# A change to a kernel

A Trainium2 kernel in Tile. Each change is traced through the code before it is run; then its result is given, and at the end why.

## The inputs

From the reference program:

~~~python
D_MODEL = 1024
BATCH = 1
SEQ = 512
DEPTH = 2
CTX_LEN = 256
GRID_W = 64
Q_BLOCK = 128
ROPE_THETA = 10000.0
EPS = 1e-6
F_GROUPS = 4
F_GROUP_DIM = 128
F_WIDTH = F_GROUPS * F_GROUP_DIM
MLA_HEADS = 8
MLA_Q_RANK = 256
MLA_KV_RANK = 256
MLA_NOPE_DIM = 64
MLA_ROPE_DIM = 32
MLA_QK_DIM = MLA_NOPE_DIM + MLA_ROPE_DIM
MLA_V_DIM = 64
MLA_WIDTH = MLA_HEADS * MLA_V_DIM
GQA_HEADS = 8
GQA_KV_HEADS = 2
GQA_GROUP = GQA_HEADS // GQA_KV_HEADS
GQA_HEAD_DIM = 64
GQA_WIDTH = GQA_HEADS * GQA_HEAD_DIM
GQA_KV_WIDTH = GQA_KV_HEADS * GQA_HEAD_DIM
N_BRANCHES = 3
D_FF = 4 * D_MODEL
N_MOD = 6
KV_COLS = MLA_KV_RANK + MLA_ROPE_DIM + 2 * GQA_KV_WIDTH
KV_SPLITS = (MLA_KV_RANK, MLA_KV_RANK + MLA_ROPE_DIM, MLA_KV_RANK + MLA_ROPE_DIM + GQA_KV_WIDTH)
REST_SPLITS = (F_WIDTH, F_WIDTH + MLA_Q_RANK, F_WIDTH + MLA_Q_RANK + GQA_WIDTH)
IN_COLS = KV_COLS + F_WIDTH + MLA_Q_RANK + GQA_WIDTH + N_BRANCHES * D_MODEL
kernel_name = "hybrid_fourier_mla_gqa_dit_prefix"
def setup_inputs(seed: int = 0) -> dict:
    key = jax.random.key(seed)
    ks = iter(jax.random.split(key, 32))
    def nrm(shape, scale):
        return jax.random.normal(next(ks), shape, jnp.float32) * scale
    def gain(shape):
        return 1.0 + nrm(shape, 0.02)
    L, D = DEPTH, D_MODEL
    beta = (8.0 * DEPTH) ** -0.25
    return {
        "x": nrm((BATCH, SEQ, D), 1.0),
        "c": nrm((BATCH, D), 1.0),
        "ctx": nrm((BATCH, CTX_LEN, D), 1.0),
        "c_ctx": nrm((D,), 1.0),
        "w_ada": nrm((L, D, N_MOD * D), 0.5 * D ** -0.5),
        "b_ada": nrm((L, N_MOD * D), 0.01),
        "w_in": nrm((L, D, IN_COLS), D ** -0.5),
        "b_gate": nrm((L, N_BRANCHES * D), 0.01),
        "mla_q_g": gain((L, MLA_Q_RANK)),
        "mla_kv_g": gain((L, MLA_KV_RANK)),
        "w_uq": nrm((L, MLA_Q_RANK, MLA_HEADS * MLA_QK_DIM), MLA_Q_RANK ** -0.5),
        "w_uk": nrm((L, MLA_KV_RANK, MLA_HEADS * MLA_NOPE_DIM), MLA_KV_RANK ** -0.5),
        "w_uv": nrm((L, MLA_KV_RANK, MLA_HEADS * MLA_V_DIM), MLA_KV_RANK ** -0.5),
        "gqa_q_g": gain((L, GQA_HEAD_DIM)),
        "gqa_k_g": gain((L, GQA_HEAD_DIM)),
        "w_fo": nrm((L, F_WIDTH, D), F_WIDTH ** -0.5),
        "w_mo": nrm((L, MLA_WIDTH, D), MLA_WIDTH ** -0.5),
        "w_go": nrm((L, GQA_WIDTH, D), GQA_WIDTH ** -0.5),
        "w_o": nrm((L, D, D), beta * D ** -0.5),
        "ln1_g": gain((L, D)),
        "ln1_b": nrm((L, D), 0.02),
        "w1": nrm((L, D, D_FF), D ** -0.5),
        "w2": nrm((L, D_FF, D), beta * D_FF ** -0.5),
        "ln2_g": gain((L, D)),
        "ln2_b": nrm((L, D), 0.02),
    }
def setup_inputs(seed=0):
    import zlib
    import numpy as np
    out = dict(_drawn_inputs(seed))
    spreads = {}
    factors = {'ctx': 8.0,
     'c_ctx': 5.103,
     'b_ada': 6.855,
     'b_gate': 8.0,
     'mla_q_g': 8.0,
     'mla_kv_g': 8.0,
     'w_uq': 8.0,
     'w_uk': 8.0,
     'w_uv': 2.696,
     'gqa_q_g': 8.0,
     'gqa_k_g': 8.0,
     'w_go': 2.734}
    for name, (base, spread) in spreads.items():
        noise = np.random.default_rng([zlib.crc32(name.encode()), seed]).standard_normal(out[name].shape)
        drawn = base * np.exp(spread * noise) if base else spread * noise
        out[name] = __import__('jax').numpy.asarray(drawn.astype(out[name].dtype))
    for name, factor in factors.items():
        out[name] = (out[name] * factor).astype(out[name].dtype)
    return out
~~~

## The kernel

This version passes the check below. Parts that the changes do not touch are left out, as marked.

~~~python
import itertools
import math
from contextlib import ExitStack
import numpy as np
import concourse.bass as bass
import concourse.tile as tile
from concourse import mybir
F32 = mybir.dt.float32
F32R = mybir.dt.float32r
AF = mybir.ActivationFunctionType
ALU = mybir.AluOpType
AXX = mybir.AxisListType.X
# ... lines 13 to 78 left out
    def at(self, part, k, sl=slice(None)):
# ... lines 80 to 84 left out
class Build:
# ... lines 86 to 91 left out
    def pool(self, es, name, bufs=1, space=None, side=None):
# ... lines 93 to 125 left out
    def two(self):
        return self.t(self.ps, [128, 2, 512], "two", bufs=2)
# ... lines 128 to 139 left out
    def unitsB(self, view, k0, nk, colpieces, scale=None, ahead=False):
# ... lines 141 to 143 left out
        for g in range(0, nk, kper):
# ... lines 145 to 151 left out
            if scale is not None:
                self.nc.gpsimd.tensor_tensor(r, r, scale.unsqueeze(1).to_broadcast([128, n, ncol]), op=ALU.mult)
# ... lines 154 to 190 left out
    def neg_mean(self, mu, rs):
        nb = self.t(self.sm, [128, 1], "nb", bufs=2)
        self.nc.vector.scalar_tensor_tensor(nb, mu, -1.0, rs, op0=ALU.mult, op1=ALU.mult)
        return nb
    def modulate(self, x, pool, cols, act, sl, quick, sums=None):
        nc = self.nc
        xn = self.t(pool, [128, D], "xn", bufs=2)
        if sums is None:
            mu, rs = self.ln_stats(x)
            nb = self.neg_mean(mu, rs)
        else:
            nm = self.t(self.sm, [128, 1], "nm", bufs=3)
            nc.vector.tensor_scalar_mul(nm, sums, -1.0 / (32 * D))
            rs = self.t(self.sm, [128, 1], "rs", bufs=3)
            nc.scalar.activation(xn, x, AF.Square, bias=nm, scale=1.0 / 32, accum_out=rs)
            nc.vector.tensor_scalar_add(rs, rs, EPS)
            nc.gpsimd.tensor_tensor(rs, rs, self.mhalf[:, 0:1], op=ALU.pow)
            nb = self.t(self.sm, [128, 1], "nb", bufs=2)
            nc.vector.scalar_tensor_tensor(nb, nm, 32.0, rs, op0=ALU.mult, op1=ALU.mult)
        yield
        nc.scalar.activation(xn, x, AF.Identity, bias=nb, scale=rs)
        yield
        if quick:
            ps = [self.two()[:, 0] for _ in range(2)]
        else:
            ps = self.two()
            ps = [ps[:, e] for e in range(2)]
        src = lambda j: ps[j // 4][:, (j % 4) * 128:(j % 4 + 1) * 128]
        for j in range(8):
            nc.tensor.transpose(src(j), xn[:, j * 128:(j + 1) * 128], self.ident)
        if quick:
            hs = [self.t(pool, [128, 4, 128], "h", bufs=2) for e in range(2)]
            for j in range(4):
                nc.vector.tensor_scalar(hs[1][:, j], src(4 + j), cols[:, 0, 4 + j:5 + j], cols[:, 1, 4 + j:5 + j], op0=ALU.mult, op1=ALU.add)
                nc.scalar.activation(hs[0][:, j], src(j), AF.Identity, bias=cols[:, 1, j:j + 1], scale=cols[:, 0, j:j + 1])
            hs = [(0, 4, hs[0]), (4, 8, hs[1])]
        else:
            h = self.t(pool, [128, 8, 128], "h", bufs=2)
            for j in range(8):
                nc.scalar.activation(h[:, j], src(j), AF.Identity, bias=cols[:, 1, j:j + 1], scale=cols[:, 0, j:j + 1])
            hs = [(0, 8, h)]
        yield
        for (k0, k1, hi), (_, _, lo) in zip(act.cols(0, sl), act.cols(1, sl)):
            for h0, h1, h in hs:
                a, b = max(h0, k0), min(h1, k1)
                if a >= b:
                    continue
                s, d = slice(a - h0, b - h0), slice(a - k0, b - k0)
                nc.scalar.copy(hi[:, d], h[:, s])
                (nc.vector if quick else nc.gpsimd).tensor_tensor(lo[:, d], h[:, s], hi[:, d].bitcast(F32), op=ALU.subtract)
    def skew(self, starts, start, newest=False, fill=iter(()), at=0):
        live = []
        i = r = 0
        while i < len(starts) or live:
            if i < len(starts) and r >= starts[i]:
                live.append(start(i))
                i += 1
            for g in live[::-1] if newest else list(live):
                if next(g, self) is self:
                    live.remove(g)
            if r >= at:
                next(fill, None)
            r += 1
    def silu(self):
        nc, A = self.nc, self.A
        cc = self.t(self.sm, [128, 2, 8], "cc", bufs=1)
        nc.sync.dma_start(cc[:, 0, :], A["c"][0].rearrange("(k p) -> p k", p=128))
        nc.scalar.dma_start(cc[:, 1, :], A["c_ctx"].rearrange("(k p) -> p k", p=128))
        s = self.t(self.sm, [128, 2, 8], "silu", bufs=1)
        nc.scalar.activation(s, cc, AF.Tanh, scale=0.5)
        nc.gpsimd.tensor_scalar_mul(cc, cc, 0.5)
        nc.vector.scalar_tensor_tensor(s, s, 1.0, cc, op0=ALU.add, op1=ALU.mult)
        self.s = s
    def start(self, hT):
        nc, A = self.nc, self.A
        with ExitStack() as es:
            lp = self.pool(es, "p1", side="right")
            self.silu()
            nc.scalar.dma_start(self.ident, A["ident"])
            xs = [self.t(lp, [128, D], "x", bufs=6) for _ in range(6)]
            bc = self.t(lp, [128, 2, 8], "bc")
            nc.scalar.dma_start(bc, A["b_ada"][0, 0:2048].rearrange("(u k p) -> p u k", p=128, u=2))
            sf = self.t(lp, [4, 2, 128], "self")
            nc.scalar.dma_start(sf, A["sel"])
            xT = [self.block([128, 8, 384], F32, small=True) for _ in range(2)]
            ada = self.w("w_ada", 0)
# ... lines 277 to 283 stand in the diff
                        w = ws[p, u, g] = self.t(lp, [128, 4, 256], "ada", bufs=self.NA)
                        c = u * D + p * 256
                        nc.sync.dma_start(w, ada[:, 4 * g:4 * g + 4, c:c + 256])
            def load_f(p):
                fs[p] = self.raw([(slice(None), F[:, 2 * p:2 * p + 2, OFF_F:OFF_CQ])], [128, 2, 512])
            def split_f(p):
                hi, lo = self.split(fs[p], [128, 2, 512])
                fs[p] = [(hi[:, k], lo[:, k]) for k in range(2)]
            def load_x(i):
                nc.sync.dma_start(xs[i], self.xrow(0, i))
            def sums(p, ps):
                rows_ps[p] = ps
                for u in range(2):
                    if (p, u) in self.ADAV:
                        continue
                    for g in range(2):
                        for k in range(4):
                            nc.tensor.matmul(ps[:2, u * 256:(u + 1) * 256], self.s[:, :, 4 * g + k], ws[p, u, g][:, k], start=(g == 0 and k == 0), stop=(g == 1 and k == 3))
                        yield
            def sums_v(p):
                for u in range(2):
                    if (p, u) not in self.ADAV:
                        continue
                    acc = accs[p, u] = [self.t(lp, [128, 256], f"macc{s}", bufs=2) for s in range(2)]
                    for k in range(8):
                        w = ws[p, u, k // 4][:, k % 4]
                        for s in range(2):
                            sc = self.s[:, s, k:k + 1]
                            if k == 0:
                                nc.vector.tensor_scalar_mul(acc[s], w, sc)
                            else:
                                nc.vector.scalar_tensor_tensor(acc[s], w, sc, acc[s], op0=ALU.mult, op1=ALU.add)
                        if k % 2:
                            yield
            def columns(p):
                v = [(p, u) in self.ADAV for u in range(2)]
                if not all(v):
                    r = self.t(lp, [2, 512], "mrow0", bufs=2)
                    c = slice(256 if v[0] else 0, 256 if v[1] else 512)
                    nc.vector.tensor_copy(r[:, c], rows_ps[p][:2, c])
                for u in range(2):
                    for e in range(2):
                        if v[u]:
                            for s in range(2):
                                nc.tensor.matmul(cols[:, s, u, 2 * p + e:2 * p + e + 1], accs[p, u][s][:, e * 128:(e + 1) * 128], self.onef, start=True, stop=True)
                            continue
                        o = u * 256 + e * 128
                        nc.tensor.matmul(cols[:, :, u, 2 * p + e], r[:, o:o + 128], self.ident[:2, :2], start=True, stop=True)
                k = slice(2 * p, 2 * p + 2)
                for s in range(2):
                    dst = self.mc[0][0][s]
                    nc.vector.tensor_add(dst[:, 1, k], cols[:, s, 0, k], bc[:, 0, k])
                    nc.vector.scalar_tensor_tensor(dst[:, 0, k], cols[:, s, 1, k], 1.0, bc[:, 1, k], op0=ALU.add, op1=ALU.add)
            def stats(i):
                ln[i] = self.ln_stats(xs[i])
            def norm(i):
                mu, rs = ln[i]
                nc.scalar.activation(xs[i], xs[i], AF.Identity, bias=self.neg_mean(mu, rs), scale=rs)
            def turn(i):
                ps = turned[i] = self.two()
                for j in range(8):
                    nc.tensor.transpose(ps[:, j // 4, (j % 4) * 128:(j % 4 + 1) * 128], xs[i][:, j * 128:(j + 1) * 128], self.ident)
            def keep(i):
                h, o = divmod(i, 3)
                nc.scalar.copy(xT[h][:, :, o * 128:(o + 1) * 128], turned[i].rearrange("p a (b c) -> p (a b) c", b=4))
            def mod(p, h):
                for j in (2 * p, 2 * p + 1):
                    v = self.t(lp, [128, 384], "h", bufs=4)
                    hi, lo = hT[h].at(0, j), hT[h].at(1, j)
                    for a, b, s in ((0, 384, 0),) if h == 0 else ((0, 128, 0), (128, 384, 1)):
# ... lines 354 to 360 stand in the diff
                    j = 2 * p + e
                    for i in range(3):
                        ts = self.where(i)[1]
                        x = [hT[h].at(q, j, ts) for q in range(2)]
                        for o, (a, b) in enumerate(((0, 0), (0, 1), (1, 0))):
                            nc.tensor.matmul(pre[3 * h + i], x[a], fs[p][e][b], start=(j == 0 and o == 0), stop=(j == 7 and o == 2))
            def all_of(g):
                for _ in g:
# ... lines 369 to 377 stand in the diff
            next(a)
            stats(0)
            stats(1)
            norm(0)
            next(a)
            turn(0)
            stats(2)
            norm(1)
            keep(0)
            next(a)
            turn(1)
            norm(2)
# ... lines 390 to 445 stand in the diff
            split_f(3)
            columns(3)
            mod(3, 0)
            products(2, 1)
            mod(3, 1)
            products(3, 0)
            products(3, 1)
            nc.vector.tensor_copy(self.sel, sf)
            nc.vector.tensor_copy(self.identr, self.ident)
        return pre
    def mod_chunk(self, l, q, streams, pool):
        nc, A = self.nc, self.A
        view = self.w("w_ada", l)
        acc = [self.t(pool, [128, 512], f"macc{s}", bufs=1) for s in range(streams)]
        for g in range(4):
            r = self.raw([(slice(None), view[:, 2 * g:2 * g + 2, q * 512:(q + 1) * 512])], [128, 2, 512])
            for k in range(2):
                for s in range(streams):
                    sc = self.s[:, s, 2 * g + k:2 * g + k + 1]
                    if g == 0 and k == 0:
                        nc.vector.tensor_scalar_mul(acc[s], r[:, k, :], sc)
                    else:
                        nc.vector.scalar_tensor_tensor(acc[s], r[:, k, :], sc, acc[s], op0=ALU.mult, op1=ALU.add)
            yield
        hl = [self.split(acc[s], [128, 512]) for s in range(streams)]
        b = self.raw([(slice(None), A["b_ada"][l, q * 512:(q + 1) * 512].unsqueeze(0))], [1, 512])
        yield
        for s in range(streams):
            ps = self.bank()
            self.chain(ps[:1, :], [(self.one[:, 0:1], x) for x in hl[s]])
            r = acc[s][0:1, :]
            nc.vector.tensor_add(r, ps[:1, :], b)
            nc.sync.dma_start(self.mods[l][s][q * 512:(q + 1) * 512].unsqueeze(0), r)
        yield
    def mod_chunks(self, l, qs, pool):
        for q, streams in qs:
            yield from self.mod_chunk(l, q, streams, pool)
    def load_cols(self, l, sub, s):
        nc = self.nc
        o = 3 * sub * D
        dst = self.mc[l][sub][s]
        m = self.mods[l][s]
        nc.sync.dma_start(dst[:, 1, :], m[o:o + D].rearrange("(k p) -> p k", p=128))
        nc.sync.dma_start(dst[:, 0, :], m[o + D:o + 2 * D].rearrange("(k p) -> p k", p=128))
        nc.vector.tensor_scalar_add(dst[:, 0, :], dst[:, 0, :], 1.0)
    def cfg(self, l):
        self.l = l
        if l == 0:
            self.T, self.NB, self.NH, self.NT = TALL, 384, 2, 6
        else:
            self.T, self.NB, self.NH, self.NT = SEQ, 512, 1, 4
        self.TPH = self.NB // 128
    def block(self, shape, dt=F32R, small=False):
        return self.t(self.hbB if small else self.hbA, shape, "hbB" if small else "hbA", dt)
    def where(self, i):
        h, o = divmod(i, self.TPH)
        return h, slice(o * 128, (o + 1) * 128)
    def halves(self):
        return [(h, slice(h * self.NB, (h + 1) * self.NB)) for h in range(self.NH)]
    def tile_list(self):
        return list(range(self.NT)) + ([4, 5] if self.l else [])
    def xrow(self, l, i):
        if l == 0:
            return self.A["x"][0, i * 128:(i + 1) * 128, :] if i < 4 else self.A["ctx"][0, (i - 4) * 128:(i - 3) * 128, :]
        return self.xs[i]
    def fourier(self, l, pre):
        nc, A = self.nc, self.A
        T = self.T
        W = 388 if l == 0 else 258
        with ExitStack() as es:
            fp = self.pool(es, f"f{l}", side="right")
            cd = self.t(fp, [128, 2, 256], "cd", F32R)
            cs = self.t(fp, [128, 2, 2, 2, 258], "cs", F32R)
            r = self.raw([(slice(None), A["dft_d"])], [128, 256])
            raws = [(cd, r)]
            for e in range(2):
                raws.append((cs[:, :, e], self.raw([(slice(None), A["dft_s"][:, e])], [128, 2, 258])))
            us = []
            for t in range(2):
                u = self.block([128, 2, 3 if l == 0 else 2, 512], small=True)
                p, q = (pre[t], pre[t + 2]) if l == 0 else pre[2 * t:2 * t + 2]
                x = self.t(fp, [128, 512], "fx", bufs=2)
                nc.scalar.copy(x, p)
                for e, op in enumerate((ALU.add, ALU.subtract)):
# ... lines 530 to 533 left out
                if l == 0:
                    self.split_to(u[:, 0, 2], u[:, 1, 2], pre[4 + t])
# ... lines 536 to 553 left out
            def group(g):
                ps = self.two()
# ... lines 556 to 565 left out
                pb, pa = self.bank(), self.bank()
                for v, p in ((1, pb), (0, pa)):
# ... lines 568 to 570 left out
                nc.scalar.copy(sb, pb[:, :W])
                f = self.t(fp, [128, T], "f", bufs=2)
                for n, o in ((SEQ, 0), (CTX, 258))[:2 if l == 0 else 1]:
                    m = n // 2
                    z = o and SEQ
                    nc.vector.tensor_sub(f[:, z:z + m + 1], pa[:, o:o + m + 1], sb[:, o:o + m + 1])
                    nc.vector.tensor_add(f[:, z + n - 1:z + m:-1], pa[:, o + 1:o + m], sb[:, o + 1:o + m])
                nc.sync.dma_start(self.oT[l][0][g], f)
            self.skew(range(4), group, newest=True)
    def small_proj(self, l, hT, es_mla, es_gqa):
# ... lines 581 to 592 left out
        with ExitStack() as es:
            tp = self.pool(es, f"sp{l}")
            def rope_tables(nm, scale):
# ... lines 596 to 602 left out
                nc.vector.tensor_tensor(tab[:, 0], rt[:, 0], gb(0, 64), op=ALU.mult)
                nc.vector.tensor_tensor(tab[:, 1, :, 0:32], rt[:, 1, :, 0:32], gb(32, 64), op=ALU.mult)
                nc.vector.tensor_tensor(tab[:, 1, :, 32:64], rt[:, 1, :, 32:64], gb(0, 32), op=ALU.mult)
# ... lines 606 to 612 left out
            def norm(src, ms):
                n = self.t(tp, [128, 256], "cn", bufs=2)
                nc.scalar.activation(n, src, AF.Identity, bias=0.0, scale=ms)
                return n
            def normT(n, gain, dst, i):
# ... lines 618 to 621 left out
                for c in range(2):
                    pc = p[:, c * 128:(c + 1) * 128]
                    nc.scalar.activation(dst[:, c, 0, s], pc, AF.Identity, bias=0.0, scale=gain[:, c:c + 1])
                    nc.vector.scalar_tensor_tensor(dst[:, c, 1, s], pc, gain[:, c:c + 1], dst[:, c, 0, s].bitcast(F32), op0=ALU.mult, op1=ALU.subtract)
# ... lines 626 to 629 left out
            def rope(pool_tag, kn, nh, cos, sin, i, bufs):
# ... lines 631 to 633 left out
                nc.gpsimd.tensor_tensor(a, kn, bc(cos, 0, 64), op=ALU.mult)
                nc.vector.tensor_tensor(b[:, :, 0:32], kn[:, :, 32:64], bc(sin, 0, 32), op=ALU.mult)
                nc.vector.tensor_tensor(b[:, :, 32:64], kn[:, :, 0:32], bc(sin, 32, 64), op=ALU.mult)
# ... lines 637 to 645 left out
            def ckv(units, tab, i):
# ... lines 647 to 650 left out
                n = norm(ps[:, 0:256], ms)
                return lambda: normT(n, kvg, ckvT, i)
            def kgvg(units, tab, i):
# ... lines 654 to 664 left out
                nc.vector.tensor_tensor(kn, ps[:, 32:160].rearrange("p (h d) -> p h d", h=2), ms.unsqueeze(2).to_broadcast([128, 2, 64]), op=ALU.mult)
                if i < 4:
                    a = self.t(tp, [128, 32], "kra", bufs=1)
                    b = self.t(tp, [128, 32], "krb", bufs=1)
                    nc.gpsimd.tensor_tensor(a, x, rk[:, 0, i, :], op=ALU.mult)
                    nc.gpsimd.tensor_tensor(b[:, 0:16], x[:, 16:32], rk[:, 1, i, 0:16], op=ALU.mult)
                    nc.gpsimd.tensor_tensor(b[:, 16:32], x[:, 0:16], rk[:, 1, i, 16:32], op=ALU.mult)
                    nc.gpsimd.tensor_tensor(x, a, b, op=ALU.add)
# ... lines 673 to 675 left out
                for e in range(2):
                    nc.gpsimd.tensor_tensor(kk[:, :, e, :], a, b, op=ALU.add)
# ... lines 678 to 686 left out
            def cq(units, tab, i):
# ... lines 688 to 691 left out
                n = norm(ps[:, 0:256], ms)
                return lambda: normT(n, qg, cqT, i)
            def queries(g):
                def f(units, tab, i):
# ... lines 696 to 700 left out
                    nc.vector.tensor_reduce(ms, sq, axis=AXX, op=ALU.add)
                    self.rstd(ms, 4)
                    kn = self.t(tp, [128, 4, 64], "qn", bufs=1)
                    nc.vector.tensor_tensor(kn, psv, ms.unsqueeze(2).to_broadcast([128, 4, 64]), op=ALU.mult)
# ... lines 705 to 738 left out
    def gates(self, l, hT, tp):
# ... lines 740 to 753 left out
        for j, unit, h, sl in order():
# ... lines 755 to 759 left out
            next(mods, None)
# ... lines 761 to 763 left out
    def interleave(self, a, na, b, nb):
        done = 0
        for i in range(na):
            next(a, None)
            while done * na < (i + 1) * nb:
                next(b, None)
# ... lines 770 to 772 left out
    def score_steps(self, hd):
# ... lines 774 to 776 left out
        def lat(i):
            ps = self.two()
# ... lines 779 to 784 left out
        def ctx():
            ps = self.two()
# ... lines 787 to 840 left out
    def branch_out(self, l, pool, b):
# ... lines 842 to 859 left out
        for h, sl in self.halves():
            o = rows(sl)
            for j in range(8):
# ... lines 863 to 877 left out
                nc.vector.scalar_tensor_tensor(g, g, 1.0, ps[:, :NB], op0=ALU.add, op1=ALU.mult)
                if b:
                    nc.gpsimd.tensor_tensor(g, g, y, op=ALU.add)
                store = lambda j=j, sl=sl, g=g: nc.sync.dma_start((self.yG if b else self.yF)[l][j][:, sl], g)
        store()
    def paced(self, gen, num, den):
        n = 0
        while True:
            n += num
            while n >= den:
                n -= den
                next(gen, None)
            yield
    def run_heads(self, heads, fill, then=None):
# ... lines 892 to 895 left out
        for n in range(len(heads) + 1):
# ... lines 897 to 904 left out
            while T or V or S:
# ... lines 906 to 908 left out
                next(fill, None)
                if not prev:
                    next(fill, None)
# ... lines 912 to 920 left out
    def normalise(self, l, branch, grp, rs, pairs):
# ... lines 922 to 924 left out
        p = self.two().rearrange("p a b -> p (a b)")
# ... lines 926 to 932 left out
        for q in range(2):
            pb = self.two()
            for h, sl in self.halves():
                self.chain(pb[:, h, :self.NB], [(self.sel[:, q, :], rr[h][0]), (self.sel[:, q, :], rr[h][1])])
            o = pairs[q]
            ov = o.rearrange("p (a b) -> p a b", a=self.NH)
            nc.vector.tensor_tensor(ov, ov, pb[:, :self.NH, :self.NB], op=ALU.mult)
# ... lines 940 to 960 left out
    def head(self, l, branch, grp, g, qf, kf, vf, prep):
# ... lines 962 to 964 left out
        class Head(dict):
            def __missing__(hd, key):
# ... lines 967 to 988 left out
    def mla(self, l, ap, fill):
        nc, A = self.nc, self.A
        T, NT, NB = self.T, self.NT, self.NB
        with ExitStack() as es:
# ... lines 993 to 1011 left out
            def prep(h):
# ... lines 1013 to 1027 left out
                for hf, s in self.halves():
# ... lines 1029 to 1034 left out
                    nc.vector.tensor_tensor(qs, ps[:, :NB], tq[:, e, s], op=ALU.mult)
# ... lines 1036 to 1050 left out
    def merge(self, l):
        nc, A = self.nc, self.A
        T, NB = self.T, self.NB
        M = [Act(*[self.block([128, 8, NB], small=(l == 0 and h == 1)) for _ in range(2)]) for h in range(self.NH)]
        with ExitStack() as es:
            tp = self.pool(es, f"mt{l}", side="right")
            gen = self.unitsM("w_mo", l)
            for jp in range(0, 8, 2):
                hi, lo = gen.next()
                for e in range(2):
# ... lines 1061 to 1065 left out
                    for h, sl in self.halves():
# ... lines 1067 to 1072 left out
                        nc.vector.scalar_tensor_tensor(g[:, sl], g[:, sl], 1.0, ps[:, :NB], op0=ALU.add, op1=ALU.mult)
# ... lines 1074 to 1076 left out
                        nc.vector.scalar_tensor_tensor(ml, y[:, sl], 0.5, mh.bitcast(F32), op0=ALU.mult, op1=ALU.subtract)
        return M
    def unitsM(self, name, l):
        b = self
        view = self.w(name, l)
        class G:
            j = 0
            def next(s):
                c = slice(s.j * 256, (s.j + 1) * 256)
                s.j += 1
                r = b.raw([(slice(None), view[:, :, c])], [128, 4, 256])
                return b.split(r, [128, 4, 256])
# ... lines 1089 to 1093 left out
    def ln_affine(self, x, g, b, st, spread=False, sums=None):
        nc = self.nc
        mu, rs = self.ln_stats(x, st)
        nc.vector.scalar_tensor_tensor(x, x, mu, g, op0=ALU.subtract, op1=ALU.mult)
        yield
        if spread:
            nc.scalar.activation(x, x, AF.Identity, bias=0.0, scale=rs)
            nc.gpsimd.tensor_tensor(x, x, b, op=ALU.add)
        elif sums is not None:
            nc.vector.scalar_tensor_tensor(x, x, rs, b, op0=ALU.mult, op1=ALU.add, accum_out=sums)
        else:
            for c in (slice(0, 512), slice(512, 1024)):
                nc.vector.scalar_tensor_tensor(x[:, c], x[:, c], rs, b[:, c], op0=ALU.mult, op1=ALU.add)
    def sums(self, on):
        return self.t(self.sm, [128, 1], "sums", bufs=3) if on else None
# ... lines 1109 to 1114 left out
    def out_proj(self, l, M, rp, lp):
# ... lines 1116 to 1124 left out
        pre = []
# ... lines 1126 to 1140 left out
        def part(i, ch):
# ... lines 1142 to 1151 left out
            nc.vector.tensor_tensor(r[:, c], ps, gms[-1][:, c], op=ALU.mult)
            nc.vector.scalar_tensor_tensor(r[:, c], xh, ALPHA, r[:, c], op0=ALU.mult, op1=ALU.add)
            self.half_stats(r, sts[i], ch)
        def tile(i):
# ... lines 1156 to 1166 left out
            sums = self.sums(i in self.MO)
            yield from self.ln_affine(r, g1, b1, sts[i], sums=sums)
# ... lines 1169 to 1172 left out
            yield from self.modulate(r, lp, self.mc[l][1][0 if i < 4 else 1], hT[h], ts, i == NT - 1, sums)
        def first():
            for unit in self.early:
                ps = self.bank()
                self.chain(ps[:, :n], self.termsA(unit, hT[0], slice(0, n)))
                pre.append(ps)
# ... lines 1179 to 1184 left out
        return hT, pre
    def mlp(self, l, hT, pre, rp, lq):
# ... lines 1187 to 1199 left out
        for g in range(NGRP):
# ... lines 1201 to 1204 left out
            def w1(j, unit, h, n0, n, ps=None):
# ... lines 1206 to 1210 left out
                nc.vector.scalar_tensor_tensor(a[:, :n], ps[:, :n], 0.0, a[:, :n], op0=ALU.max, op1=ALU.mult)
                self.split_to(U[h][:, j, 0, n0:n0 + n], U[h][:, j, 1, n0:n0 + n], a[:, :n])
                if g:
                    next(mods, None)
            if g == 0:
                us = self.early
                for h, n0, n in [(h, 0, NB) for h in range(2)] if self.NH == 2 else [(0, 0, 256), (0, 256, 256)]:
                    for j, unit in enumerate(us):
                        w1(j, unit, h, n0, n, pre.pop(0) if pre else None)
                for j, unit in enumerate(self.unitsA(v1, len(us) * 128, gcf - len(us)), len(us)):
                    for h in range(self.NH):
                        w1(j, unit, h, 0, NB)
            else:
                for j, unit in enumerate(self.unitsA(v1, g * gcf * 128, gcf)):
                    for h in range(self.NH):
                        w1(j, unit, h, 0, NB)
            if g == NGRP - 2:
                for i in range(0, NT, 4):
                    gm = self.t(lq, [128, D], "gm", bufs=1 if l else 2)
                    nc.sync.dma_start(gm, self.mods[l][i // 4][5 * D:6 * D].partition_broadcast(128))
                    gms.append(gm)
                n = NT // self.NH
                x1 = [self.block([128, n, D], F32, small=(l == 0)) for _ in range(self.NH)]
                for i in range(NT):
                    nc.sync.dma_start(x1[i // n][:, i % n], self.x1[l][i])
            if g < NGRP - 1:
                for ch in range(2):
                    c = slice(ch * 512, (ch + 1) * 512)
                    units = {ch: self.unitsB(v2, g * gcf, gcf, [(ch * 512, (ch + 1) * 512)])}
                    for i in range(NT):
                        ps = self.bank()
                        self.chain(ps, w2_terms(U, units, i, ch))
                        if i % 2:
                            next(mods, None)
                        if g == 0:
                            nc.scalar.copy(acc[i][:, c], ps)
                        else:
                            nc.vector.tensor_add(acc[i][:, c], acc[i][:, c], ps)
                        if g == NGRP - 2 and ch == 1:
                            nc.gpsimd.tensor_tensor(acc[i], acc[i], gms[i // 4], op=ALU.mult)
                            nc.vector.scalar_tensor_tensor(acc[i], x1[i // n][:, i % n], ALPHA, acc[i], op0=ALU.mult, op1=ALU.add)
            if g == NGRP - 3:
                for _ in mods:
                    pass
                if l == 0:
                    self.early = [self.unitsB(self.w("w_in", 1), 0, 8, [(OFF_F, OFF_F + 256)], ahead=True)]
        es.close()
        return acc, U, w2_terms, gcf, gms
    def mlp_end(self, l, acc, U, w2_terms, gcf, gms, lp, after, fill):
        nc, A = self.nc, self.A
        NT = self.NT
        v2 = self.w("w2", l)
        g2, b2 = self.affine_rows(lp, "ln2_g", l), self.affine_rows(lp, "ln2_b", l)
        one = NT == 4
        units = {ch: self.unitsB(v2, (NGRP - 1) * gcf, gcf, [(ch * 512, (ch + 1) * 512)], gms[0][:, ch * 512:(ch + 1) * 512] if one else None) for ch in range(2)}
        def tile(i):
            r = acc[i]
            n = 256 if one and i == NT - 1 else 512
            st = self.t(self.sm, [128, 4, 6], "st4", bufs=2)
            for x in range(D // n):
                c = slice(x * n, (x + 1) * n)
                ch, o = divmod(x * n, 512)
                ps = self.bank()
                self.chain(ps[:, :n], w2_terms(U, units, i, ch, slice(o, o + n)))
                if one:
                    nc.vector.tensor_add(r[:, c], r[:, c], ps[:, :n])
                else:
                    t = self.t(lp, [128, 512], "yg", bufs=2)
                    nc.vector.tensor_tensor(t, ps, gms[i // 4][:, c], op=ALU.mult)
                    (nc.vector if i in self.QA else nc.gpsimd).tensor_tensor(r[:, c], r[:, c], t, op=ALU.add)
                nc.vector.bn_stats(st[:, x], r[:, c])
            yield
            sums = self.sums(not one and i in self.ME)
            yield from self.ln_affine(r, g2, b2, st[:, :D // n], one and i < NT - 1, sums)
            yield from after(i, r, sums)
        self.skew(range(NT), tile, fill=fill, at=5)
        for _ in fill:
            pass
    def run(self):
        tc, nc, A = self.tc, self.nc, self.A
        es = self.es
        self.NW = 5
# ... lines 1293 to 1299 stand in the diff
        self.QA = (2, 3, 4, 5)
        cp = self.pool(es, "const")
        self.sm = self.pool(es, "small")
        self.wp = self.pool(es, "w")
        self.ps = self.pool(es, "ps", space=PSUM)
        dp = self.pool(es, "dram", space=DRAM)
        self.ident = self.t(cp, [128, 128], "ident")
        self.identr = self.t(cp, [128, 128], "identr", F32R)
        self.mhalf = self.t(cp, [128, 8], "mhalf")
        nc.gpsimd.memset(self.mhalf, -0.5)
        self.onef = self.t(cp, [128, 1], "onef")
        nc.gpsimd.memset(self.onef, 1.0)
        self.one = self.t(cp, [128, 2], "one", F32R)
        nc.vector.tensor_scalar_mul(self.one, self.mhalf[:, 0:2], -2.0)
        self.sel = self.t(cp, [4, 2, 128], "sel", F32R)
        mc = self.t(cp, [128, 2, 2, 2, 2, 8], "mc")
        self.mc = [[[mc[:, l, u, s] for s in range(2)] for u in range(2)] for l in range(2)]
        dt = lambda shape, nm: self.t(dp, shape, nm)
        self.mods = [[dt([6 * D], f"md{l}{s}") for s in range(2)] for l in range(2)]
        T = [TALL, SEQ]
        self.oT = [[dt([4, 128, T[l]], f"oT{l}{b}") for b in range(3)] for l in range(2)]
        self.gT = [dt([24, 128, T[l]], f"gT{l}") for l in range(2)]
        self.yF = [dt([8, 128, T[l]], f"yF{l}") for l in range(2)]
        self.yG = [dt([8, 128, T[l]], f"yG{l}") for l in range(2)]
        self.x1 = [[dt([128, D], f"x1{l}{i}") for i in range(T[l] // 128)] for l in range(2)]
        self.xs = [dt([128, D], f"xs{i}") for i in range(4)]
        hb_es = ExitStack()
        self.cfg(0)
        self.hbB = self.pool(es, "hbB", bufs=2)
        self.hbA = self.pool(hb_es, "hbA0", bufs=4)
        hT = [Act(self.block([128, 8, 384]), self.block([128, 8, 384])) for _ in range(2)]
        with self.tc.manual_schedule():
            pre = self.start(hT)
        for l in range(DEPTH):
            self.cfg(l)
            self.fourier(l, pre)
            if l:
                exf.close()
            em, eg = ExitStack(), ExitStack()
            with ExitStack() as e2:
                gtp = self.pool(e2, f"gt{l}")
                nt = len(self.tile_list())
                gates = self.gates(l, hT, gtp)
                self.interleave(self.small_proj(l, hT, em, eg), 2 * nt + 3 * self.NT, gates, 24 * self.NH - self.LATE)
                heads = self.gqa_heads(l)
                first_scores = heads[0]["scores"] = self.score_steps(heads[0])
                for _ in range(4):
                    first_scores.pop(0)()
                    next(gates, None)
                for _ in gates:
                    pass
            with ExitStack() as ea:
                ap = self.ap = self.pool(ea, f"at{l}")
                steps, calls = 32 * self.NH, 9 * (7 if l == 0 else 6)
                fill = self.branch_out(l, ap, 0)
                self.run_heads(heads, self.paced(fill, steps, calls), lambda: self.mla_weights(l))
                eg.close()
                fill = itertools.chain(fill, self.branch_out(l, ap, 2))
                self.mla(l, ap, self.paced(fill, steps - self.KEEP, calls))
                for _ in fill:
                    pass
            em.close()
            M = self.merge(l)
            if l == 0:
                for s in range(2):
                    self.load_cols(0, 1, s)
            else:
                self.load_cols(1, 1, 0)
            self.NX = 2 if l == 0 else 4
            ex = ExitStack()
            self.wx = self.pool(ex, f"wx{l}", side="right")
            er = ExitStack()
            rp = self.pool(er, f"rows{l}", bufs=self.NT, side="right")
            with ExitStack() as e2:
                lp = self.pool(e2, f"op{l}", side="right")
                hT, pre = self.out_proj(l, M, rp, lp)
            lq = self.pool(er, f"lq{l}", side="right")
            acc, U, w2t, gcf, gms = self.mlp(l, hT, pre, rp, lq)
            e2 = ExitStack()
            lp = self.pool(e2, f"le{l}", side="right")
            if l == 0:
# ... lines 1381 to 1383 left out
                def after(i, r, sums):
# ... lines 1385 to 1393 left out
                    yield from self.modulate(r, lp, self.mc[1][0][0 if i < 4 else 1], act, slice(j * 128, (j + 1) * 128), i in self.QK, sums)
            else:
                def after(i, r, sums):
# ... lines 1397 to 1400 left out
            pre = []
            def begin():
                for x in range(2):
                    if x:
                        self.early.append(self.unitsB(self.w("w_in", 1), 0, 8, [(OFF_F + 256, OFF_CQ)]))
                    for i in range(4):
                        if i % 2 == 0:
                            pre.append(self.bank())
                        act, s = nxt["h"][0], slice(i * 128, (i + 1) * 128)
                        ts = self.termsB(lambda k: (act.at(0, k, s), act.at(1, k, s)), self.early[x])
                        self.chain(pre[-1][:, i % 2 * 256:(i % 2 + 1) * 256], ts[0::3] + ts[1::3] + ts[2::3])
# ... lines 1412 to 1439 left out
~~~

## The check

Each version is built for the chip and then run in the instruction-level simulator with its race detector on. The run must end, and the outputs must be finite and agree with the reference within bounds. A version can fail by a data race, a semaphore race, a deadlock, NaN or inf, wrong values, a read of memory that it has not written, or a refusal by the build. The simulator fills memory that was never written with NaN and refuses most reads of bytes that still belong to an earlier tile. Tile gives a tile its slot at its first write; tiles of one tag take their slots in the order in which the code first writes them, while other ready work may be reordered; a deadlock over slots is found when the kernel is built.

## Change 1, to the kernel above

~~~diff
--- before.py
+++ after.py
@@ -277,7 +277,7 @@
             F = self.w("w_in", 0)
             ws, fs, rows_ps, accs, ln, turned = {}, {}, {}, {}, {}, {}
             def load(p, after=()):
-                for u in range(2):
+                for u in sorted(range(2), key=lambda u: (p, u) not in self.ADAV):
                     for g in range(2):
                         if (u, g) in after:
                             load_x(after[u, g])
@@ -354,7 +354,7 @@
                         m = self.mc[0][0][s]
                         x = xT[h][:, j, a:b]
                         nc.scalar.activation(hi[:, a:b], x, AF.Identity, bias=m[:, 1, j:j + 1], scale=m[:, 0, j:j + 1])
-                        (nc.vector if j % 2 else nc.gpsimd).tensor_scalar(v[:, a:b], x, m[:, 0, j:j + 1], m[:, 1, j:j + 1], op0=ALU.mult, op1=ALU.add)
+                        nc.gpsimd.tensor_scalar(v[:, a:b], x, m[:, 0, j:j + 1], m[:, 1, j:j + 1], op0=ALU.mult, op1=ALU.add)
                     nc.vector.tensor_sub(lo, v, hi.bitcast(F32))
             def products(p, h):
                 for e in range(2):
@@ -369,9 +369,9 @@
                     pass
             load(0, {(0, 0): 0, (0, 1): 1, (1, 0): 2})
             load_f(0)
-            load(1)
             for i in range(3, 6):
                 load_x(i)
+            load(1)
             load_f(1)
             a = sums(0, self.bank())
             cols = self.bank()[:, 0:32].rearrange("p (s u j) -> p s u j", s=2, u=2)
@@ -390,56 +390,54 @@
             keep(1)
             all_of(a)
             turn(2)
+            stats(3)
             keep(2)
             columns(0)
             split_f(0)
             mod(0, 0)
             load(2)
             load_f(2)
+            norm(3)
+            stats(4)
             pre = [self.bank() for _ in range(3)]
             products(0, 0)
-            a = sums(1, self.two()[:, 0])
-            v = sums_v(1)
-            stats(3)
-            next(v, None)
-            stats(4)
-            norm(3)
-            next(a, None)
-            next(v, None)
             stats(5)
             norm(4)
+            v = sums_v(1)
+            next(v)
+            norm(5)
             turn(3)
             keep(3)
-            next(a, None)
-            norm(5)
             turn(4)
             keep(4)
-            next(a, None)
             turn(5)
             keep(5)
-            all_of(a)
+            mod(0, 1)
             all_of(v)
+            pa, pb = self.two(), self.two()
+            pre += [pa[:, 0], pa[:, 1], pb[:, 0]]
+            products(0, 1)
+            all_of(sums(1, pb[:, 1]))
             load(3)
             load_f(3)
-            pa, pb = self.two(), self.two()
-            pre += [pa[:, 0], pa[:, 1], pb[:, 0]]
-            mod(0, 1)
+            split_f(1)
             columns(1)
-            products(0, 1)
             mod(1, 0)
-            split_f(1)
+            v = sums_v(2)
+            next(v)
+            next(v)
             mod(1, 1)
+            all_of(sums(2, pb[:, 1]))
             products(1, 0)
+            all_of(v)
+            split_f(2)
+            columns(2)
+            mod(2, 0)
+            v = sums_v(3)
+            next(v)
+            next(v)
+            mod(2, 1)
             products(1, 1)
-            all_of(sums_v(2))
-            all_of(sums(2, pb[:, 1]))
-            columns(2)
-            split_f(2)
-            mod(2, 0)
-            mod(2, 1)
-            v = sums_v(3)
-            next(v, None)
-            next(v, None)
             all_of(sums(3, pb[:, 1]))
             products(2, 0)
             all_of(v)
@@ -1293,7 +1291,7 @@
         self.KEEP = 8
         self.LATE = 3
         self.NA = 8
-        self.ADAV = {(1, 0), (2, 0), (2, 1), (3, 0)}
+        self.ADAV = {(1, 1), (2, 1), (3, 1)}
         self.MO = (0, 1, 2, 3, 4, 5)
         self.ME = (0, 1, 2, 3, 4, 5)
         self.QK = (5,)
~~~

### Trace

1. The hunks, in order.
- `load(p)`: the loop over `u` becomes `sorted(range(2), key=... not in self.ADAV)`. This touches the order in which tag "ada" (`bufs=self.NA`, 8) is first written.
- `mod`: `v` is always computed on `nc.gpsimd`. Touches tag "h" (`bufs=4`), `xT` and `mc`.
- `load(1)` moves behind `load_x(3..5)`. Touches the sync queue and tag "x".
- The main sequence is re-ordered: stats/norm/turn/keep for 3 to 5, `sums(1)` moved into `pb[:, 1]`, and `split_f`, `columns`, `sums_v`, `sums` and `products` shifted. Touches tags "two", "macc0/1", "mrow0", raw/split and the small statistics tags.
- `ADAV` goes from `{(1,0),(2,0),(2,1),(3,0)}` to `{(1,1),(2,1),(3,1)}`.

2. The sorted loop. For p=0 no pair is in `ADAV`, so both keys are True; the sort is stable and gives u=0,1. The dictionary `{(0,0):0,(0,1):1,(1,0):2}` is still met with all three keys, so x0, x1 and x2 are loaded. For p=1,2,3 the key of u=1 is False, so the order is 1,0. `ws[p, u, g]` is keyed by name, so every reader finds its own tile.

3. Slots of "ada". `load(0)` fills four slots, `load(1)` four more. `load(2)` takes over the tiles of p=0. Their readers are `sums(0)`, finished by `all_of(a)` ahead of `columns(0)` and `load(2)`. `load(3)` takes over those of p=1. Their readers are `sums_v(1)` for u=1 (`all_of(v)`) and `sums(1)` for u=0 (`all_of(sums(1, pb[:, 1]))`), both written just above `load(3)`. No slot waits for a reader that comes later in the code.

4. Does `columns(p)` still read what was written? For p=1: `v = [False, True]`, so `c = slice(0, 256)`. `sums(1)` skips u=1 and writes `ps[:2, 0:256]` with start at g=0,k=0 and stop at g=1,k=3. The copy reads exactly `rows_ps[p][:2, 0:256]`. Then u=0 uses `r[:, 0:128]` and `r[:, 128:256]`, inside the copied half. For u=1 it reads `accs[1, 1][s]`, both halves of 256. p=2 and p=3 are identical in form. p=0 has `c = 0:512` with both u summed on the PE. `rows_ps[p]` is set at the first step of the generator, which `all_of` takes.

5. Generators. `sums_v(p)` now handles one u, with a yield at k=1,3,5,7: four yields. p=1 takes one `next`, then `all_of(v)`. p=2 takes two, then `all_of(v)` before `columns(2)`. p=3 takes two, then the unchanged `all_of(v)` before `columns(3)`. No bare `next(v)` meets an end. The names are rebound only after exhaustion: v of p=1 ends before `v = sums_v(2)`, and v of p=2 ends before `v = sums_v(3)`.

6. Accumulators "macc0/1", two slots each. The live pairs are (1,1), (2,1), (3,1). `accs[2,1]` takes the second slot. `accs[3,1]` takes the slot of `accs[1,1]`, last read in `columns(1)`, long before. "mrow0" with two slots: `columns(2)` reuses that of `columns(0)`, read there only.

7. PSUM, tag "two", two slots of two banks. First writes run turned[0..5], pa, pb. turn(3) needs keep(1), turn(4) needs keep(2), turn(5) needs keep(3): each is written earlier. `pa` takes the slot of turned[4] and `pb` that of turned[5]; `keep(4)` and `keep(5)` precede `products(0, 1)`, which is their first write. The former extra `self.two()[:, 0]` for `sums(1)` is gone, so the ring has one tile fewer.

8. Is bank `pb[:, 1]` overwritten before it is read? The sequence is sums(1), columns(1) copy, sums(2), columns(2) copy, sums(3), columns(3) copy. Each copy lies between the two sums, and Tile tracks the write-after-read.

9. Does the `start` in `pb[:, 1]` disturb `pre[5]` in `pb[:, 0]`? The shape `[128, 2, 512]` F32 puts each at 2 KiB, one bank apiece. The Trainium skill's PSUM page says that the first-matmul flag clears bits only in the bank holding the output, so the open group of `pre[5]` keeps its partial sum.

10. Accumulation order of `products`. For h=0: (0,0), (1,0), (2,0), (3,0). For h=1: (0,1), (1,1), (2,1), (3,1). Start is at j=0 and stop at j=7 in both. `pre += [...]` is executed before `products(0, 1)` indexes `pre[3..5]`. "bank" is requested five times as before; the sums(0) bank is read by `columns(0)` ahead of the `pre` banks.

11. Inputs of each product. products(0,1) needs mod(0,1), which follows keep(5) and columns(0). products(1,0) needs split_f(1) and mod(1,0), both above it. products(1,1) needs mod(1,1): above. products(2,0) needs split_f(2), columns(2), mod(2,0): above. products(2,1) needs mod(2,1): above. `columns(p)` precedes `mod(p, ·)` for every p, so `mc` holds the columns j=2p, 2p+1 when read.

12. Split and raw rings; their sizes are in lines left out. Can more be live than before? Now split_f(2) is written before products(1,1), so the pairs of fs[1] and fs[2] are live together. Formerly split_f(3) stood ahead of products(2,1), with fs[2] and fs[3] both live; that code remains. The maximum stays two pairs: fs[0] ends at products(0,1), before split_f(1); fs[1] ends at products(1,1), before split_f(3). Unsplit raw tiles at `load_f(3)` are 1, 2 and 3, as formerly; were a split tile to hold its raw slot, fs[0] is already done at that point, so the demand is smaller.

13. Statistics. The order is stats(3), norm(3), stats(4), stats(5), norm(4), norm(5): at most two results live, equal to stats(0), stats(1), norm(0). norm(i) precedes turn(i) for 3, 4, 5. `stats(3)` reads xs[3], whose load is now ahead of load(1). The "x" tiles are first written 0 to 5, as before.

14. `mod` on GPSIMD. `v`, `xT` (pool hbB) and `mc` are in SBUF; the skill's ban on GPSIMD touching PSUM is not met. The instruction is the one used for even j. `nc.vector.tensor_sub(lo, v, hi...)` crosses engines and is synchronised by Tile. Four "h" slots are each released by that subtract, within the same trip.

15. Weighing. The arithmetic stays fp32 on either engine, so only the rounding order changes for the halves that moved between PE and DVE. The riskiest new access is sums(1) and sums(2) sharing `pb[:, 1]` with the following sums; the `columns(p)` copy standing between each two closes it. The residual doubt is the unseen ring sizes of raw and split, whose peak demand does not grow. The forecast is that the version passes.

Verdict before the run: it passes the check (chance of passing: 92 in 100).

### Result

The version passed the check.

## Why change 1 passed

A near version deadlocked:

~~~text
DeadlockException: Deadlock detected!
Tile two_110_363 (needed by I-418, InstMatmult from kernel.py::301) is waiting for a slot of tag 'two' of pool 'ps' (bufs=2); all of that tag's slots are held by two_114_398, two_115_399.
Tile ada_118_430 (needed by I-431, InstDMACopy from kernel.py::286) is waiting for a slot of tag 'ada' of pool 'p1' (bufs=8); all of that tag's slots are held by ada_116_426, ada_117_428, ada_61_164, ada_62_166, ada_89_281, ada_90_283, ada_91_285, ada_92_287.
If the tiles on a line above must be live at the same time, raise bufs= for their tag or give some of them another tag.
  line 1436, in kernel: program(nc, arrays)
[cut]
~~~

From that version to this one:

~~~diff
--- before.py
+++ after.py
@@ -411,5 +411,4 @@
             turn(4)
             keep(4)
-            p1 = self.two()
             turn(5)
             keep(5)
@@ -419,5 +418,5 @@
             pre += [pa[:, 0], pa[:, 1], pb[:, 0]]
             products(0, 1)
-            all_of(sums(1, p1[:, 0]))
+            all_of(sums(1, pb[:, 1]))
             load(3)
             load_f(3)
~~~

The fragile place is tag "two" (two slots) once `pa` and `pb` are written. `products(0, 1)` first writes both, through `pre[3..5]`. Those groups stay open to j=7 and are returned in `pre`, so neither slot is freed inside `start`. Any new "two" tile that the PE first writes after that point inside `start`, ahead of the last `products`, could never get a slot.

`all_of(sums(1, pb[:, 1]))` keeps this right: it uses the spare bank of a tile already held. `columns(1)` copies that bank out before `sums(2, pb[:, 1])` writes it, and `columns(2)` does so before `sums(3, pb[:, 1])`.

The near version called `p1 = self.two()` before `turn(5)` but first wrote it in `sums(1, p1[:, 0])`, after `products(0, 1)`. A slot is given at first write, a Tile rule, not at the call. The message fits: `two_110_363` waits at a matmul, I-418, while `two_114_398` and `two_115_399`, likely `pa` and `pb`, hold both slots. The "ada" line is a consequence: `sums(1)` is stuck, so `ada_61_164` and `ada_62_166`, likely the u=0 tiles of `load(1)`, are not released and `load(3)` waits.

In the kernel before the change, `sums(1, self.two()[:, 0])` was first stepped before `turn(3)`, ahead of `pa` and `pb`.

The trace in hindsight. Step 7 decided it: it listed first writes in the order `turned[0..5]`, `pa`, `pb`, and saw that the extra tile for `sums(1)` was gone. Steps 8 and 9 closed the reuse of `pb[:, 1]`. One detail of step 4 is false, without effect: for p=0 the first step of `sums(0)`, which sets `rows_ps[0]`, is taken by a bare `next(a)`, not by `all_of`. Recounted: four yields in `sums_v` for one u, two "macc" slots for three tiles in turn, eight "ada" slots filled by `load(0)` and `load(1)`, and five requests for a bank.

Step 12 rested on the left-out ring sizes of raw and split. The pass settles that they build without deadlock; behaviour on a chip was not run.

To carry over. When a re-ordering moves a partial sum past the first write of tiles held to the end of the phase, count that tag's slots in first-write order, not in the order of the tile calls, and check that the moved write lands in a tile already held or has a slot that is released.
